# A change to a kernel

A Trainium2 kernel in Tile for eight cores. Each change is traced through the code before it is run; then its result is given, and at the end why.

## The inputs

From the reference program:

~~~python
D_MODEL = 1024
BATCH = 1
SEQ = 1024
DEPTH = 1
HEAD_DIM = 64
N_HEADS_A = 8
N_HEADS_B = 4
N_HEADS_MEM = 4
W_A = N_HEADS_A * HEAD_DIM
W_B = N_HEADS_B * HEAD_DIM
W_M = N_HEADS_MEM * HEAD_DIM
MIX_WIDTH = W_A + W_B + W_M
DILATED_PATTERNS = ((128, 1), (512, 4), (2048, 16))
N_IDX_HEADS = 8
IDX_DIM = 64
TOPK_MAX = 256
N_MEM = 256
Q_BLOCK = 128
RMS_EPS = 1e-6
SPLIT_SIZES = (W_A, W_A, W_A, W_B, HEAD_DIM, HEAD_DIM, W_M, MIX_WIDTH,
               N_IDX_HEADS * IDX_DIM, IDX_DIM, N_IDX_HEADS)
IN_COLS = W_A * 3 + W_B + 2 * HEAD_DIM + W_M + MIX_WIDTH + N_IDX_HEADS * IDX_DIM + IDX_DIM + N_IDX_HEADS
kernel_name = "hybrid_dilated_dsa_memory_block"
_drawn_inputs = setup_float32
def setup_float32(seed: int = 0) -> dict:
    key = jax.random.key(0)
    ks = jax.random.split(key, 8)
    f32 = jnp.float32
    x = jax.random.normal(ks[0], (BATCH, SEQ, D_MODEL), f32)
    mem = jax.random.normal(ks[1], (BATCH, N_MEM, D_MODEL), f32)
    g_in = 1.0 + 0.01 * jax.random.normal(ks[2], (DEPTH, D_MODEL), f32)
    g_mem = 1.0 + 0.01 * jax.random.normal(ks[3], (DEPTH, D_MODEL), f32)
    w_in = jax.random.normal(ks[4], (DEPTH, D_MODEL, IN_COLS), f32) * (D_MODEL ** -0.5)
    w_mem_kv = jax.random.normal(ks[5], (DEPTH, D_MODEL, 2 * W_M), f32) * (D_MODEL ** -0.5)
    w_out = jax.random.normal(ks[6], (DEPTH, MIX_WIDTH, D_MODEL), f32) * (MIX_WIDTH ** -0.5)
    g_final = 1.0 + 0.01 * jax.random.normal(ks[7], (D_MODEL,), f32)
    return {"x": x, "mem": mem, "g_in": g_in, "g_mem": g_mem, "w_in": w_in,
            "w_mem_kv": w_mem_kv, "w_out": w_out, "g_final": g_final}
def setup_float32(seed=0):
    import zlib
    import numpy as np
    out = dict(_drawn_inputs(seed))
    spreads = {}
    factors = {'g_in': 4.214, 'g_mem': 8.0, 'g_final': 5.722}
    for name, (base, spread) in spreads.items():
        noise = np.random.default_rng([zlib.crc32(name.encode()), seed]).standard_normal(out[name].shape)
        drawn = base * np.exp(spread * noise) if base else spread * noise
        out[name] = __import__('jax').numpy.asarray(drawn.astype(out[name].dtype))
    for name, factor in factors.items():
        out[name] = (out[name] * factor).astype(out[name].dtype)
    return out
def setup_inputs():
    return {k: jnp.asarray(v).astype(jnp.bfloat16) for k, v in setup_float32(0).items()}
~~~

## The kernel

This version passes the check below. Lines that stand in the diff are not repeated here, as marked.

~~~python
# ... lines 1 to 3 stand in the diff
from concourse.replica_groups import get_cc_xor_peer_info
BF = mybir.dt.bfloat16
FH = mybir.dt.float16
F32 = mybir.dt.float32
AF = mybir.ActivationFunctionType
OP = mybir.AluOpType
AX = mybir.AxisListType
GROUPS = [list(range(8))]
T = 1024
NIT = 7
NEG = -60000.0
def input_shard_spec():
    ax = ("core_a", "core_b", "hbm")
    return {"x": (None, ax, None), "mem": (None, ax, None)}
def _toeplitz():
    q = np.arange(128)[:, None]
    u = np.arange(1024)[None, :]
    d = q - u + 896
    m = ((d >= 0) & (d <= 128)).astype(int) + ((d >= 0) & (d <= 512) & (d % 4 == 0)) + ((d >= 0) & (d % 16 == 0))
    return np.where(m > 0, np.log(np.maximum(m, 1)), NEG).astype(np.float16)
def kernel(tc, ins, outs):
    nc = tc.nc
    x, mem, w, wkv, wo = ins["x"][0], ins["mem"][0], ins["w_in"][0], ins["w_mem_kv"][0], ins["w_out"][0]
    gin, gmem, gfin = ins["g_in"], ins["g_mem"], ins["g_final"]
    pid = nc.sync.partition_id()
    c_id = nc.inline_tensor(np.eye(128, dtype=np.float16), name="c_id")
    c_T = nc.inline_tensor(_toeplitz(), name="c_T")
    kr = np.stack([np.ones(T), np.arange(T)]).astype(np.float16)
    c_kr = nc.inline_tensor(kr, name="c_kr")
    qb = np.zeros((2, 4, 128), np.float16)
    for h in range(4):
        qb[1, h] = 2.0 ** (-2 * (h + 1))
    c_qb = nc.inline_tensor(qb, name="c_qb")
    qa = np.zeros((8, 2, T), np.float16)
    for h in range(8):
        qa[h, 1] = 2.0 ** (-(h + 1))
# ... lines 40 to 52 stand in the diff
        def small(shape=(128, 512), dt=F32):
            return psm.tile(list(shape), dt, name="small")
        def mm(out, lhsT, rhs, start, stop):
            nc.tensor.matmul(out, lhsT=lhsT, rhs=rhs, start=start, stop=stop)
        def after(load, inst):
# ... lines 58 to 111 stand in the diff
            nc.vector.tensor_tensor_reduce(out=junk[:, 512:1024], in0=src[:, 512:1024], in1=src[:, 512:1024], scale=1.0,
                                           scalar=1024 * 1e-6, op0=OP.mult, op1=OP.add, accum_out=ss[:, 1:2])
            ms = sb.tile([n, 1], F32, name=name + "_ms")
# ... lines 115 to 123 stand in the diff
                pt = small((128, 4, n), FH)
# ... lines 125 to 157 stand in the diff
        wIs = sb.tile([128, 8], F32, name="wIs")
        nc.vector.tensor_copy(wIs[:], ps[:, 0:8])
        diag = sb.tile([128, 8, 128], FH, name="diag")
        for h in range(8):
# ... lines 162 to 243 stand in the diff
        for k in range(8):
# ... lines 245 to 369 stand in the diff
        nc.vector.tensor_scalar(out=msy[:], in0=ssy[:, 0:1], scalar1=ssy[:, 1:2], scalar2=1.0 / 1024, op0=OP.add, op1=OP.mult)
# ... lines 371 to 395 stand in the diff
~~~

## The check

Each version is built for the chip and then run in the instruction-level simulator with its race detector on. The run must end, and the outputs must be finite and agree with the reference within bounds. A version can fail by a data race, a semaphore race, a deadlock, NaN or inf, wrong values, a read of memory that it has not written, or a refusal by the build. The simulator fills memory that was never written with NaN and refuses most reads of bytes that still belong to an earlier tile. Tile gives a tile its slot at its first write; tiles of one tag take their slots in the order in which the code first writes them, while other ready work may be reordered; a deadlock over slots is found when the kernel is built.

## Change 1, to the kernel above

~~~diff
--- before.py
+++ after.py
@@ -1,3 +1,4 @@
+from contextlib import ExitStack
 import numpy as np
 import concourse.bass as bass
 from concourse import mybir
@@ -40,13 +41,15 @@
     c_qa = nc.inline_tensor(qa, name="c_qa")
     tk = (np.arange(8)[:, None] * 128 + np.arange(128)[None]).astype(np.float32)[:, :, None]
     c_tok = nc.inline_tensor(tk, name="c_tok")
-    w3 = np.broadcast_to((3.0 ** -(np.arange(NIT) + 1.0))[None], (128, NIT)).astype(np.float32)
-    c_w3 = nc.inline_tensor(np.ascontiguousarray(np.concatenate([w3, 2 * w3, np.broadcast_to(np.arange(8.0)[None], (128, 8))], 1).astype(np.float32)), name="c_w3")
+    w3 = 3.0 ** -(np.arange(NIT + 1) + 1.0)
+    tab = np.concatenate([w3[:NIT], w3[1:] - w3[:NIT], 2 * w3[1:] - w3[:NIT], [2 * w3[0]], np.arange(8.0)])
+    c_w3 = nc.inline_tensor(np.tile(tab[None], (128, 1)).astype(np.float32), name="c_w3")
     with (
         tc.sbuf_pool(name="sb", bufs=1) as sb,
         tc.sbuf_pool(name="wk", bufs=3) as wk,
-        tc.psum_pool(name="pbig", bufs=3) as pbig,
-        tc.psum_pool(name="psm", bufs=2) as psm,
+        tc.psum_pool(name="pbig", bufs=2) as pbig,
+        tc.psum_pool(name="psm", bufs=4) as psm,
+        ExitStack() as es,
     ):
         def big(dt=F32):
             return pbig.tile([128, 1024], dt, name="big")
@@ -58,54 +61,68 @@
             tc.add_manual_dep(load.ins, inst.ins.name,
                               mybir.DependencyInfo(mybir.DependencyClass.Sync, mybir.DependencyReason.DATA),
                               reason="later load")
+        ET = mybir.EngineType
         wr = w.rearrange("(k p) c -> p k c", p=128)
         xo = sb.tile([128, 1024], BF, name="xo")
-        nc.sync.dma_start(out=xo[:], in_=x)
         ident = sb.tile([128, 128], FH, name="ident")
-        nc.sync.dma_start(out=ident[:], in_=c_id[:])
         g16 = sb.tile([16, 128], BF, name="g16")
-        nc.sync.dma_start(out=g16[0:8, :], in_=gin[0].rearrange("(k p) -> k p", p=128))
-        nc.sync.dma_start(out=g16[8:16, :], in_=gmem[0].rearrange("(k p) -> k p", p=128))
         wI = sb.tile([128, 8, 584], BF, name="wI")
-        nc.sync.dma_start(out=wI[:], in_=wr[:, :, 3200:3784])
         mo = sb.tile([32, 1024], BF, name="mo")
-        nc.sync.dma_start(out=mo[:], in_=mem)
         tok = sb.tile([128, 1], F32, name="tok")
-        nc.sync.dma_start(out=tok[:], in_=c_tok[bass.ds(pid, 1), :, :].rearrange("a p b -> (a p) b"))
-        w3t = sb.tile([128, 2 * NIT + 8], F32, name="w3t")
-        nc.sync.dma_start(out=w3t[:], in_=c_w3[:])
+        w3t = sb.tile([128, 3 * NIT + 9], F32, name="w3t")
+        wB = sb.tile([128, 8, 384], BF, name="wB")
         wA = sb.tile([128, 8, 4, 64], BF, name="wA")
-        for i, off in enumerate((0, 512, 1024, 2176)):
-            nc.sync.dma_start(out=wA[:, :, i, :], in_=wr[:, :, bass.ds(pid * 64 + off, 64)])
+        wM = sb.tile([128, 8, 256], BF, name="wM")
+        wKV = sb.tile([128, 8, 512], BF, name="wKV")
+        tmask = sb.tile([128, 1024], FH, name="tmask")
+        wG = sb.tile([128, 8, 512], BF, name="wG")
+        woT = sb.tile([128, 8, 1024], BF, name="woT")
+        gf = sb.tile([128, 1024], BF, name="gf")
         kA = sb.tile([66, 1024], FH, name="kA")
         kB = sb.tile([66, 1024], FH, name="kB")
         qA = sb.tile([66, 1024], FH, name="qA")
         qB = sb.tile([66, 4, 128], FH, name="qB")
-        nc.sync.dma_start(out=kA[64:66, :], in_=c_kr[:])
-        nc.sync.dma_start(out=kB[64:66, :], in_=c_kr[:])
-        nc.sync.dma_start(out=qA[64:66, :], in_=c_qa[bass.ds(pid, 1), :, :].rearrange("a p b -> (a p) b"))
-        nc.sync.dma_start(out=qB[64:66, :, :], in_=c_qb[:])
+        recv1 = sb.tile([128, 8, 128], FH, name="recv1")
+        hAll = sb.tile([128, 8, 8, 128], FH, name="hAll")
+        recv3 = sb.tile([128, 8, 322], FH, name="recv3")
+        rA = sb.tile([128, 8, 64], FH, name="rA")
+        yall = [sb.tile([128, 8, 256], BF, name=f"yall{c}") for c in range(4)]
+        for t in yall:
+            nc.vector.memset(t[:, 1:8, :], 0.0)
+        es.enter_context(tc.manual_schedule(engines={ET.PE, ET.Activation, ET.DVE, ET.Pool, ET.SP}))
+        cc = es.enter_context(tc.collective(
+            replica_groups=GROUPS, sems=8,
+            shared_outs=[recv1[:], hAll[:], recv3[:], rA[:]] + [t[:] for t in yall]))
+        sem = cc.sems
+        ld = nc.sync.dma_start
+        ld(out=xo[:], in_=x)
+        ld(out=ident[:], in_=c_id[:])
+        ld(out=g16[0:8, :], in_=gin[0].rearrange("(k p) -> k p", p=128))
+        ld(out=g16[8:16, :], in_=gmem[0].rearrange("(k p) -> k p", p=128))
+        ld(out=wI[:], in_=wr[:, :, 3200:3784])
+        ld(out=tok[:], in_=c_tok[bass.ds(pid, 1), :, :].rearrange("a p b -> (a p) b"))
+        ld(out=w3t[:], in_=c_w3[:])
+        ld(out=mo[:], in_=mem)
+        ld(out=wB[:], in_=wr[:, :, 1536:1920])
+        ld(out=kA[64:66, :], in_=c_kr[:])
+        ld(out=kB[64:66, :], in_=c_kr[:])
+        ld(out=qA[64:66, :], in_=c_qa[bass.ds(pid, 1), :, :].rearrange("a p b -> (a p) b"))
+        ld(out=qB[64:66, :, :], in_=c_qb[:])
         nhalf = sb.tile([128, 1], F32, name="nhalf")
         nc.gpsimd.memset(nhalf[:], -0.5)
         io = sb.tile([128, 1024], F32, name="io")
         nc.gpsimd.iota(io[:], pattern=[[1, 1024]], base=0, channel_multiplier=0, allow_small_or_imprecise_dtypes=True)
-        qM = sb.tile([65, 4, 128], FH, name="qM")
-        nc.gpsimd.memset(qM[64:65, :, :], 0.0)
-        kM = sb.tile([65, 4, 256], FH, name="kM")
-        nc.gpsimd.memset(kM[64:65, :, :], 1.0)
         vA = sb.tile([128, 8, 65], FH, name="vA")
         nc.gpsimd.memset(vA[:, :, 64:65], 2.0)
-        vB = sb.tile([128, 8, 65], FH, name="vB")
-        nc.gpsimd.memset(vB[:, :, 64:65], 2.0)
-        vM = sb.tile([128, 8, 65], FH, name="vM")
-        nc.gpsimd.memset(vM[:, :, 64:65], 2.0)
-        yall = sb.tile([128, 8, 1024], BF, name="yall")
-        nc.gpsimd.memset(yall[:], 0.0)
+        vM = sb.tile([128, 4, 2, 65], FH, name="vM")
+        nc.gpsimd.memset(vM[:, :, :, 64:65], 2.0)
+        send3 = sb.tile([128, 322], FH, name="send3")
+        nc.gpsimd.memset(send3[64:128, 0:128], 0.0)
+        nc.gpsimd.memset(send3[:, 192:194], 2.0)
         gp = small()
         mm(gp[:, 0:16], g16[:], ident[0:16, 0:16], True, True)
         g32 = sb.tile([128, 2, 8], F32, name="g32")
-        nc.vector.tensor_copy(g32[:].rearrange("p a b -> p (a b)"), gp[:, 0:16])
-        def norm_T(src, n, gsel, name):
+        def norm_stats(src, n, name):
             junk = sb.tile([n, 1024], BF, name=name + "_j")
             ss = sb.tile([n, 2], F32, name=name + "_ss")
             nc.scalar.activation(junk[:, 0:512], src[:, 0:512], AF.Square, accum_out=ss[:, 0:1])
@@ -115,9 +132,11 @@
             nc.vector.tensor_scalar(out=ms[:], in0=ss[:, 0:1], scalar1=ss[:, 1:2], scalar2=1.0 / 1024, op0=OP.add, op1=OP.mult)
             r = sb.tile([n, 1], F32, name=name + "_r")
             nc.gpsimd.tensor_tensor(out=r[:], in0=ms[:], in1=nhalf[0:n, :], op=OP.pow)
+            return r
+        def norm_T(src, r, n, gsel, name):
             xn = sb.tile([n, 1024], FH, name=name + "_xn")
             hT = sb.tile([128, 8, n], FH, name=name + "_hT")
-            last = None
+            pts = []
             for half in range(2):
                 hs = slice(half * 512, half * 512 + 512)
                 nc.vector.tensor_scalar(out=xn[:, hs], in0=src[:, hs], scalar1=r[:, 0:1], scalar2=None, op0=OP.mult)
@@ -125,33 +144,31 @@
                 for k in range(4):
                     kk = half * 4 + k
                     nc.tensor.transpose(pt[:, k, :], xn[:, kk * 128:(kk + 1) * 128], ident[0:n, 0:n])
-                last = nc.vector.tensor_tensor(
-                    out=hT[:, half * 4:half * 4 + 4, :], in0=pt[:],
-                    in1=g32[:, gsel, half * 4:half * 4 + 4].unsqueeze(2).to_broadcast([128, 4, n]), op=OP.mult)
-            return hT, last
-        hT, _ = norm_T(xo, 128, 0, "x")
+                pts.append(pt)
+            nc.vector.tensor_tensor(out=hT[:, 0:4, :], in0=pts[0][:],
+                                    in1=g32[:, gsel, 0:4].unsqueeze(2).to_broadcast([128, 4, n]), op=OP.mult)
+            for k in range(4):
+                nc.scalar.activation(hT[:, 4 + k, :], pts[1][:, k, :], AF.Copy, scale=g32[:, gsel, 4 + k:5 + k])
+            return hT
+        rx = norm_stats(xo, 128, "x")
+        nc.vector.tensor_copy(g32[:].rearrange("p a b -> p (a b)"), gp[:, 0:16])
+        hT = norm_T(xo, rx, 128, 0, "x")
         send1 = sb.tile([128, 128], FH, name="send1")
         ps = small()
         for k in range(8):
             mm(ps[0:64, 0:128], wI[:, k, 512:576], hT[:, k, :], k == 0, k == 7)
         nc.scalar.copy(send1[0:64, :], ps[0:64, 0:128])
         ev = nc.vector.tensor_copy(send1[64:128, :], ps[0:64, 0:128])
-        recv1 = sb.tile([128, 8, 128], FH, name="recv1")
-        with tc.collective(replica_groups=GROUPS, shared_outs=[recv1[:]], sems=1) as cc:
-            (s1,) = cc.sems
-            inc = cc.remote_dma_broadcast_einops(recv1[:], send1[:], remote_sem=s1, repeat="R p f -> S p R f")
-            cc.wait_inc(s1, inc, acquire=[recv1[:]])
-        hAll = sb.tile([128, 8, 8, 128], FH, name="hAll")
-        with tc.collective(replica_groups=GROUPS, shared_outs=[hAll[:]], sems=1) as cc:
-            (s2,) = cc.sems
-            inc = cc.remote_dma_broadcast_einops(hAll[:], hT[:], remote_sem=s2, repeat="R p k f -> S p R k f")
-            cc.wait_inc(s2, inc, acquire=[hAll[:]])
+        inc = cc.remote_dma_broadcast_einops(recv1[:], send1[:], remote_sem=sem[0], repeat="R p f -> S p R f")
+        cc.wait_inc(sem[0], inc, acquire=[recv1[:]])
+        inc = cc.remote_dma_broadcast_einops(hAll[:], hT[:], remote_sem=sem[1], repeat="R p k f -> S p R k f")
+        cc.wait_inc(sem[1], inc, acquire=[hAll[:]])
         qI = sb.tile([128, 4, 128], FH, name="qI")
         for t in range(4):
             ps = small()
             for k in range(8):
                 mm(ps[:, 0:128], wI[:, k, t * 128:(t + 1) * 128], hT[:, k, :], k == 0, k == 7)
-            nc.scalar.activation(qI[:, t, :], ps[:, 0:128], AF.Copy, scale=0.125)
+            evq = nc.scalar.activation(qI[:, t, :], ps[:, 0:128], AF.Copy, scale=0.125)
         ps = small()
         for k in range(8):
             mm(ps[:, 0:8], hT[:, k, :], wI[:, k, 576:584], k == 0, k == 7)
@@ -162,82 +179,16 @@
             nc.vector.tensor_scalar(out=diag[:, h, :], in0=ident[:], scalar1=wIs[:, h:h + 1], scalar2=None, op0=OP.mult)
         caus = sb.tile([128, 1024], F32, name="caus")
         nc.vector.tensor_scalar(out=caus[:], in0=io[:], scalar1=tok[:, 0:1], scalar2=-1e30, op0=OP.is_gt, op1=OP.mult)
-        wB = sb.tile([128, 8, 640], BF, name="wB")
-        d = nc.sync.dma_start(out=wB[:], in_=wr[:, :, 1536:2176])
-        after(d, ev)
-        wkvr = wkv.rearrange("(k p) c -> p k c", p=128)
-        wKV = sb.tile([128, 8, 512], BF, name="wKV")
-        after(nc.sync.dma_start(out=wKV[:], in_=wkvr), ev)
-        tmask = sb.tile([128, 1024], FH, name="tmask")
-        after(nc.sync.dma_start(out=tmask[:], in_=c_T[:]), ev)
-        wG = sb.tile([128, 8, 512], BF, name="wG")
-        after(nc.sync.dma_start(out=wG[:], in_=wr[:, :, 2688:3200]), ev)
-        woT = sb.tile([128, 8, 1024], BF, name="woT")
-        after(nc.sync.dma_start(out=woT[:], in_=wo.rearrange("(k p) c -> p k c", p=128)), ev)
-        gf = sb.tile([128, 1024], BF, name="gf")
-        after(nc.sync.dma_start(out=gf[:], in_=gfin[:].unsqueeze(0).to_broadcast([128, 1024])), ev)
-        score = big()
-        for h in range(8):
-            lg = big()
-            po = (h % 2) * 64
-            for c in range(2):
-                mm(lg[:, c * 512:(c + 1) * 512], qI[po:po + 64, h // 2, :], recv1[po:po + 64, c * 4:(c + 1) * 4, :], True, True)
-            rl = wk.tile([128, 1024], FH, name="rl")
-            if h % 2 == 0:
-                nc.scalar.activation(rl[:], lg[:], AF.Relu)
-            else:
-                nc.vector.tensor_scalar(out=rl[:], in0=lg[:], scalar1=0.0, scalar2=None, op0=OP.max)
-            for c in range(2):
-                mm(score[:, c * 512:(c + 1) * 512], diag[:, h, :], rl[:, c * 512:(c + 1) * 512], h == 0, h == 7)
-        amax = sb.tile([128, 1], F32, name="amax")
-        nc.vector.tensor_reduce(out=amax[:], in_=score[:], axis=AX.X, op=OP.max, apply_absolute_value=True)
-        W = sb.tile([128, 2], F32, name="W")
-        nc.vector.tensor_scalar(out=W[:, 0:1], in0=amax[:], scalar1=2.002, scalar2=1e-20, op0=OP.mult, op1=OP.add)
-        nc.vector.tensor_scalar(out=W[:, 1:2], in0=W[:, 0:1], scalar1=0.5, scalar2=None, op0=OP.mult)
-        ssb = sb.tile([128, 1024], F32, name="ssb")
-        nc.vector.scalar_tensor_tensor(out=ssb[:], in0=score[:], scalar=W[:, 1:2], in1=caus[:], op0=OP.add, op1=OP.add)
-        wt = sb.tile([128, 2 * NIT], F32, name="wt")
-        nc.vector.tensor_scalar(out=wt[:], in0=w3t[:, 0:2 * NIT], scalar1=W[:, 0:1], scalar2=None, op0=OP.mult)
-        lo = wk.tile([128, 1], F32, name="lo")
-        nc.vector.memset(lo[:], 0.0)
-        jd = sb.tile([128, 1024], BF, name="jd")
-        ja = sb.tile([128, 1024], BF, name="ja")
-        for i in range(NIT):
-            p1 = wk.tile([128, 1], F32, name="p1")
-            np2 = wk.tile([128, 1], F32, name="np2")
-            nc.vector.scalar_tensor_tensor(out=np2[:], in0=lo[:], scalar=-1.0, in1=wt[:, NIT + i:NIT + i + 1], op0=OP.mult, op1=OP.subtract)
-            nc.vector.tensor_tensor(out=p1[:], in0=lo[:], in1=wt[:, i:i + 1], op=OP.add)
-            c2 = wk.tile([128, 1], F32, name="c2")
-            nc.scalar.activation(ja[:], ssb[:], AF.Sign, bias=np2[:, 0:1], scale=1.0, accum_out=c2[:])
-            c1 = wk.tile([128, 1], F32, name="c1")
-            nc.vector.tensor_scalar(out=jd[:], in0=ssb[:], scalar1=p1[:, 0:1], scalar2=None, op0=OP.is_ge, op1=OP.add, accum_out=c1[:])
-            a1 = wk.tile([128, 1], F32, name="a1")
-            nc.vector.scalar_tensor_tensor(out=a1[:], in0=c1[:], scalar=255.5, in1=wt[:, i:i + 1], op0=OP.is_ge, op1=OP.mult)
-            a2 = wk.tile([128, 1], F32, name="a2")
-            nc.vector.scalar_tensor_tensor(out=a2[:], in0=c2[:], scalar=-512.5, in1=wt[:, i:i + 1], op0=OP.is_ge, op1=OP.mult)
-            lo2 = wk.tile([128, 1], F32, name="lo")
-            nc.vector.scalar_tensor_tensor(out=lo2[:], in0=a1[:], scalar=a2[:, 0:1], in1=lo[:], op0=OP.add, op1=OP.add)
-            lo = lo2
-        hi = sb.tile([128, 1], F32, name="hi")
-        nc.vector.tensor_tensor(out=hi[:], in0=lo[:], in1=wt[:, NIT - 1:NIT], op=OP.add)
-        below = sb.tile([128, 1024], F32, name="below")
-        nlow = sb.tile([128, 1], F32, name="nlow")
-        nhi = sb.tile([128, 1], F32, name="nhi")
-        nc.vector.tensor_scalar(out=nhi[:], in0=hi[:], scalar1=-1.0, scalar2=None, op0=OP.mult)
-        nc.scalar.activation(ja[:], ssb[:], AF.Sign, bias=nhi[:, 0:1], scale=1.0, accum_out=nlow[:])
-        nc.vector.scalar_tensor_tensor(out=below[:], in0=ssb[:], scalar=hi[:, 0:1], in1=ssb[:], op0=OP.is_lt, op1=OP.mult)
-        top = sb.tile([128, 8], F32, name="top")
-        nc.vector.max(out=top[:], in_=below[:])
-        rk = sb.tile([128, 1], F32, name="rk")
-        nc.vector.tensor_scalar(out=rk[:], in0=nlow[:], scalar1=-0.5, scalar2=-256.0 - 1.0, op0=OP.mult, op1=OP.add)
-        oh = sb.tile([128, 8], F32, name="oh")
-        th = sb.tile([128, 1], F32, name="th")
-        nc.vector.scalar_tensor_tensor(out=oh[:], in0=w3t[:, 2 * NIT:2 * NIT + 8], scalar=rk[:, 0:1], in1=top[:], op0=OP.is_equal, op1=OP.mult, accum_out=th[:])
-        nc.vector.tensor_tensor(out=th[:], in0=th[:], in1=lo[:], op=OP.max)
-        sel = sb.tile([128, 1024], FH, name="sel")
-        nc.vector.tensor_scalar(out=sel[:], in0=ssb[:], scalar1=th[:, 0:1], scalar2=NEG, op0=OP.is_lt, op1=OP.mult)
-        send3 = sb.tile([128, 320], FH, name="send3")
-        nc.gpsimd.memset(send3[64:128, 192:320], 0.0)
+        first = ld(out=wKV[:], in_=wkv.rearrange("(k p) c -> p k c", p=128))
+        after(first, evq)
+        for i, off in enumerate((0, 512, 1024, 2176)):
+            ld(out=wA[:, :, i, :], in_=wr[:, :, bass.ds(pid * 64 + off, 64)])
+        ld(out=wG[:], in_=wr[:, :, 2688:3200])
+        ld(out=wM[:], in_=wr[:, :, 1920:2176])
+        ld(out=tmask[:], in_=c_T[:])
+        ld(out=woT[:], in_=wo.rearrange("(k p) c -> p k c", p=128))
+        ld(out=gf[:], in_=gfin[:].unsqueeze(0).to_broadcast([128, 1024]))
+        rm = norm_stats(mo, 32, "m")
         ps = small()
         for k in range(8):
             mm(ps[0:64, 0:128], wB[:, k, 256:320], hT[:, k, :], k == 0, k == 7)
@@ -245,125 +196,253 @@
             mm(ps[:, 128:192], hT[:, k, :], wB[:, k, 320:384], k == 0, k == 7)
         nc.scalar.copy(send3[0:64, 0:128], ps[0:64, 0:128])
         nc.scalar.copy(send3[:, 128:192], ps[:, 128:192])
-        mT, _ = norm_T(mo, 32, 1, "m")
+        ps = small()
+        for t in range(2):
+            for k in range(8):
+                mm(ps[:, t * 128:(t + 1) * 128], wB[:, k, t * 128:(t + 1) * 128], hT[:, k, :], k == 0, k == 7)
+        dv = qB[0:64, :, :].rearrange("p (t a) f -> p t a f", a=2)
+        for a in range(2):
+            nc.scalar.activation(dv[:, :, a, :], ps[a * 64:a * 64 + 64, 0:256].rearrange("p (t f) -> p t f", t=2), AF.Copy, scale=0.125)
+        mT = norm_T(mo, rm, 32, 1, "m")
+        score = [small(), small()]
+        rls = {}
+        def lgt(t):
+            pr, c = t // 2, t % 2
+            lg = big()
+            for a in range(2):
+                mm(lg[:, a * 512:(a + 1) * 512], qI[a * 64:a * 64 + 64, pr, :], recv1[a * 64:a * 64 + 64, c * 4:(c + 1) * 4, :], True, True)
+            rl = wk.tile([128, 1024], FH, name="rl")
+            if t in (1, 3, 5):
+                nc.vector.tensor_scalar(out=rl[:], in0=lg[:], scalar1=0.0, scalar2=None, op0=OP.max)
+            else:
+                nc.scalar.activation(rl[:], lg[:], AF.Relu)
+            rls[t] = rl
+        def acc(t):
+            pr, c = t // 2, t % 2
+            for a in range(2):
+                h = pr * 2 + a
+                mm(score[c][:], diag[:, h, :], rls[t][:, a * 512:(a + 1) * 512], h == 0, h == 7)
+        for t in range(10):
+            if t < 8:
+                lgt(t)
+            if t >= 2:
+                acc(t - 2)
         ps = small()
         for j in range(4):
             for k in range(8):
                 mm(ps[:, j * 32:(j + 1) * 32], wKV[:, k, j * 128:(j + 1) * 128], mT[:, k, :], k == 0, k == 7)
-        for h in range(4):
-            hp = slice((h % 2) * 64, (h % 2) * 64 + 64)
-            nc.scalar.copy(send3[64:128, h * 32:(h + 1) * 32], ps[hp, (h // 2) * 32:(h // 2) * 32 + 32])
-            nc.scalar.copy(send3[0:64, 192 + h * 32:192 + (h + 1) * 32], ps[hp, 64 + (h // 2) * 32:64 + (h // 2) * 32 + 32])
-        recv3 = sb.tile([128, 8, 320], FH, name="recv3")
-        with tc.collective(replica_groups=GROUPS, shared_outs=[recv3[:]], sems=1) as cc:
-            (s3,) = cc.sems
-            inc = cc.remote_dma_broadcast_einops(recv3[:], send3[:], remote_sem=s3, repeat="R p f -> S p R f")
-            cc.wait_inc(s3, inc, acquire=[recv3[:]])
-        for (dst, off) in ((qB, 0), (qM, 384)):
-            ps = small()
-            for t in range(2):
-                for k in range(8):
-                    mm(ps[:, t * 128:(t + 1) * 128], wB[:, k, off + t * 128:off + (t + 1) * 128], hT[:, k, :], k == 0, k == 7)
-            dv = dst[0:64, :, :].rearrange("p (t a) f -> p t a f", a=2)
-            for a in range(2):
-                nc.scalar.activation(dv[:, :, a, :], ps[a * 64:a * 64 + 64, 0:256].rearrange("p (t f) -> p t f", t=2), AF.Copy, scale=0.125)
-        def silu2(dst, src, n):
-            t1 = wk.tile([128, 512], FH, name="th1")
-            nc.scalar.activation(t1[:, 0:n], src, AF.Tanh, scale=0.5)
-            nc.vector.scalar_tensor_tensor(out=dst, in0=t1[:, 0:n], scalar=1.0, in1=src, op0=OP.add, op1=OP.mult)
+        nc.scalar.copy(send3[:, 194:322], ps[:, 0:128])
+        inc = cc.remote_dma_broadcast_einops(recv3[:], send3[:], remote_sem=sem[2], repeat="R p f -> S p R f")
+        cc.wait_inc(sem[2], inc, acquire=[recv3[:]])
+        am = sb.tile([128, 2], F32, name="am")
+        for c in range(2):
+            nc.vector.tensor_reduce(out=am[:, c:c + 1], in_=score[c][:], axis=AX.X, op=OP.max, apply_absolute_value=True)
+        W = sb.tile([128, 1], F32, name="W")
+        nc.vector.tensor_scalar(out=W[:], in0=am[:, 0:1], scalar1=am[:, 1:2], scalar2=1.001, op0=OP.max, op1=OP.mult)
+        ssb = sb.tile([128, 1024], F32, name="ssb")
+        wt = sb.tile([128, 3 * NIT + 1], F32, name="wt")
+        nc.vector.tensor_scalar(out=wt[:], in0=w3t[:, 0:3 * NIT + 1], scalar1=W[:, 0:1], scalar2=2.0, op0=OP.mult, op1=OP.mult)
+        for c in range(2):
+            cs = slice(c * 512, (c + 1) * 512)
+            nc.vector.scalar_tensor_tensor(out=ssb[:, cs], in0=score[c][:], scalar=W[:, 0:1], in1=caus[:, cs], op0=OP.add, op1=OP.add)
+        gA = sb.tile([128, 8, 64], FH, name="gA")
         gs = sb.tile([128, 512], FH, name="gs")
-        ps = small()
-        for k in range(8):
-            mm(ps[:], hT[:, k, :], wG[:, k, :], k == 0, k == 7)
-        silu2(gs[:], ps[:], 512)
-        nc.gpsimd.tensor_copy(kB[0:64, :].rearrange("p (r f) -> p r f", r=8), recv3[0:64, :, 0:128])
-        nc.gpsimd.tensor_copy(vB[:, :, 0:64], recv3[:, :, 128:192])
-        vMT = sb.tile([64, 4, 256], FH, name="vMT")
-        nc.scalar.copy(kM[0:64, :, :].rearrange("p h (r f) -> p h r f", r=8), recv3[64:128, :, 0:128].rearrange("p r (h f) -> p h r f", h=4))
-        nc.gpsimd.tensor_copy(vMT[:].rearrange("p h (r f) -> p h r f", r=8), recv3[0:64, :, 192:320].rearrange("p r (h f) -> p h r f", h=4))
-        pt = small((128, 8, 64), FH)
-        for h in range(4):
-            for b in range(2):
-                nc.tensor.transpose(pt[:, h * 2 + b, :], vMT[:, h, b * 128:(b + 1) * 128], ident[0:64, 0:64])
-        nc.scalar.copy(vM[:, :, 0:64], pt[:])
-        gA = sb.tile([128, 8, 64], FH, name="gA")
+        qM = sb.tile([128, 2, 128], FH, name="qM")
+        vMT = sb.tile([128, 2, 256], FH, name="vMT")
         wqk = wA[:].rearrange("p k a c -> p k (a c)")
-        for c in range(2):
+        def f_qk(c):
             ps = small()
             for k in range(8):
                 mm(ps[:], wqk[:, k, 0:128], hAll[:, c * 4:(c + 1) * 4, k, :], k == 0, k == 7)
             nc.scalar.activation(qA[0:64, c * 512:(c + 1) * 512], ps[0:64, :], AF.Copy, scale=0.125)
             nc.scalar.copy(kA[0:64, c * 512:(c + 1) * 512], ps[64:128, :])
-        for c in range(2):
+        def f_v(c):
             ps = small((128, 4, 128))
             for b in range(4):
                 for k in range(8):
                     mm(ps[:, b, :], hAll[:, c * 4 + b, k, :], wqk[:, k, 128:256], k == 0, k == 7)
+            t1 = wk.tile([128, 4, 64], FH, name="th2")
             nc.scalar.copy(vA[:, c * 4:(c + 1) * 4, 0:64], ps[:, :, 0:64])
-            t1 = wk.tile([128, 4, 64], FH, name="th2")
             nc.scalar.activation(t1[:], ps[:, :, 64:128], AF.Tanh, scale=0.5)
-            nc.vector.scalar_tensor_tensor(out=gA[:, c * 4:(c + 1) * 4, :], in0=t1[:], scalar=1.0, in1=ps[:, :, 64:128], op0=OP.add, op1=OP.mult)
-        def unit(q, kk, K, nb, v, mask, gate, dst):
-            n = nb * 128
+            return lambda: nc.vector.scalar_tensor_tensor(out=gA[:, c * 4:(c + 1) * 4, :], in0=t1[:], scalar=1.0, in1=ps[:, :, 64:128], op0=OP.add, op1=OP.mult)
+        def f_gate():
+            ps = small()
+            for k in range(8):
+                mm(ps[:], hT[:, k, :], wG[:, k, :], k == 0, k == 7)
+            t1 = wk.tile([128, 512], FH, name="th1")
+            nc.scalar.activation(t1[:], ps[:], AF.Tanh, scale=0.5)
+            return lambda: nc.vector.scalar_tensor_tensor(out=gs[:], in0=t1[:], scalar=1.0, in1=ps[:], op0=OP.add, op1=OP.mult)
+        def f_m():
+            ps = small()
+            for t in range(2):
+                for k in range(8):
+                    mm(ps[:, t * 128:(t + 1) * 128], wM[:, k, t * 128:(t + 1) * 128], hT[:, k, :], k == 0, k == 7)
+            nc.scalar.activation(qM[:].rearrange("p t f -> p (t f)"), ps[:, 0:256], AF.Copy, scale=0.125)
+            nc.gpsimd.tensor_copy(kB[0:64, :].rearrange("p (r f) -> p r f", r=8), recv3[0:64, :, 0:128])
+            nc.gpsimd.tensor_copy(vMT[:].rearrange("p t (r f) -> p t r f", r=8), recv3[:, :, 258:322].rearrange("p r (t f) -> p t r f", t=2))
+            pt = small((128, 4, 128), FH)
+            for t in range(2):
+                for b in range(2):
+                    nc.tensor.transpose(pt[:, t * 2 + b, :], vMT[:, t, b * 128:(b + 1) * 128], ident[:])
+            for b in range(2):
+                nc.scalar.copy(vM[:, :, b, 0:64].rearrange("p (t a) f -> p t a f", a=2),
+                               pt[:, :, :].rearrange("p (t b) (a f) -> p t b a f", b=2, a=2)[:, :, b])
+        oBM = sb.tile([128, 512], FH, name="oBM")
+        oA = sb.tile([128, 8, 64], FH, name="oA")
+        seq = [("A", i) for i in range(8)] + [("M", 0)] + [("B", i) for i in range(4)]
+        st = {}
+        def u_S(j):
+            kind, i = seq[j]
             S = big()
-            for c0 in range(0, n, 512):
-                c1 = min(n, c0 + 512)
-                mm(S[:, c0:c1], q[0:K], kk[0:K, c0:c1], True, True)
-            nm = wk.tile([128, 1], FH, name="nm")
-            if mask is not None:
-                mx = wk.tile([128, 1], F32, name="mx")
-                junk = wk.tile([128, 1024], BF, name="ju")
-                nc.vector.tensor_tensor_reduce(out=junk[:, 0:n], in0=S[:, 0:n], in1=mask, scale=1.0, scalar=-3e38,
-                                               op0=OP.add, op1=OP.max, accum_out=mx[:])
-                nc.vector.tensor_scalar(out=nm[:], in0=mx[:], scalar1=-1.0, scalar2=None, op0=OP.mult)
+            P = wk.tile([128, 1024], FH, name="P")
+            if kind == "M":
+                for h in range(4):
+                    hp = slice((h % 2) * 64, (h % 2) * 64 + 64)
+                    co = 194 + (h // 2) * 32
+                    mm(S[:, (h // 2) * 256 + (h % 2) * 512:(h // 2) * 256 + (h % 2) * 512 + 256], qM[hp, h // 2, :], recv3[hp, :, co:co + 32], True, True)
+                nm = wk.tile([128, 4], F32, name="nm4")
+                nc.vector.tensor_reduce(out=nm[:], in_=S[:].rearrange("p (h m) -> p h m", h=4), axis=AX.X, op=OP.max, negate=True)
+                for s in range(4):
+                    nc.scalar.activation(P[:, s * 256:(s + 1) * 256], S[:, s * 256:(s + 1) * 256], AF.Exp, bias=nm[:, s:s + 1], scale=1.0)
+                nb = 8
             else:
-                with nc.allow_low_precision(reason="softmax shift"):
-                    nc.vector.tensor_reduce(out=nm[:], in_=S[:, 0:n], axis=AX.X, op=OP.max, negate=True)
-            row = small()
-            mm(row[64:65, 0:128], nm[:, 0:1], ident[:], True, True)
-            nc.scalar.copy(q[64:65], row[64:65, 0:128])
-            ST = big()
+                if kind == "A":
+                    q, kk, nb, mask = qA[:, i * 128:(i + 1) * 128], kA, i + 1, tmask[:, 1024 - (i + 1) * 128:1024]
+                else:
+                    q, kk, nb, mask = qB[:, i, :], kB, 8, sel[:]
+                n = nb * 128
+                for c0 in range(0, n, 512):
+                    c1 = min(n, c0 + 512)
+                    mm(S[:, c0:c1], q, kk[:, c0:c1], True, True)
+                nm = wk.tile([128, 1], F32, name="nm")
+                sm = wk.tile([128, 1024], F32, name="sm")
+                nc.vector.tensor_tensor_reduce(out=sm[:, 0:n], in0=S[:, 0:n], in1=mask, scale=-1.0, scalar=3e38,
+                                               op0=OP.add, op1=OP.min, accum_out=nm[:])
+                nc.scalar.activation(P[:, 0:n], sm[:, 0:n], AF.Exp, bias=nm[:, 0:1], scale=-1.0)
+            st[j] = (P, nb)
+        def u_T(j):
+            P, nb = st[j]
+            pt = small((128, 8, 128), FH)
             for b in range(nb):
-                mm(ST[:, b * 128:(b + 1) * 128], kk[0:K, b * 128:(b + 1) * 128], q[0:K], True, mask is None)
-                if mask is not None:
-                    mm(ST[:, b * 128:(b + 1) * 128], mask[:, b * 128:(b + 1) * 128], ident[:], False, True)
-            P = wk.tile([128, 1024], FH, name="P")
-            nc.scalar.activation(P[:, 0:n], ST[:, 0:n], AF.Exp)
-            O = small()
-            for b in range(nb):
-                mm(O[:, 0:65], P[:, b * 128:(b + 1) * 128], v[:, b, :], b == 0, b == nb - 1)
-            rl = wk.tile([128, 1], F32, name="rl_")
-            nc.vector.reciprocal(rl[:], O[:, 64:65])
-            nc.vector.scalar_tensor_tensor(out=dst, in0=O[:, 0:64], scalar=rl[:, 0:1], in1=gate, op0=OP.mult, op1=OP.mult)
-        oBM = sb.tile([128, 512], FH, name="oBM")
-        for h in range(4):
-            unit(qB[:, h, :], kB, 66, 8, vB, sel[:], gs[:, h * 64:(h + 1) * 64], oBM[:, h * 64:(h + 1) * 64])
-        for h in range(4):
-            hs = slice(256 + h * 64, 256 + (h + 1) * 64)
-            unit(qM[:, h, :], kM[:, h, :], 65, 2, vM[:, 2 * h:2 * h + 2, :], None, gs[:, hs], oBM[:, hs])
-        oA = sb.tile([128, 8, 64], FH, name="oA")
-        for i in range(8):
-            n = (i + 1) * 128
-            unit(qA[:, i * 128:(i + 1) * 128], kA, 66, i + 1, vA, tmask[:, 1024 - n:1024], gA[:, i, :], oA[:, i, :])
-        rA = sb.tile([128, 8, 64], FH, name="rA")
-        with tc.collective(replica_groups=GROUPS, shared_outs=[rA[:]], sems=1) as cc:
-            (s4,) = cc.sems
-            inc = cc.remote_dma_broadcast_einops(rA[:], oA[:], remote_sem=s4, rearrange="R p S f -> S p R f")
-            cc.wait_inc(s4, inc, acquire=[rA[:]])
+                nc.tensor.transpose(pt[:, b, :], P[:, b * 128:(b + 1) * 128], ident[:])
+            PT = wk.tile([128, 8, 128], FH, name="PT")
+            nc.scalar.copy(PT[:, 0:nb, :], pt[:, 0:nb, :])
+            st[j] = (PT, nb)
+        Os = {}
+        def u_PV(j):
+            kind, i = seq[j]
+            PT, nb = st[j]
+            if kind == "M" or i % 4 == 0:
+                O = small((128, 4, 65))
+                Os[0] = O
+            O = Os[0]
+            if kind == "M":
+                for s in range(4):
+                    h = (s % 2) * 2 + s // 2
+                    for b in range(2):
+                        mm(O[:, h, :], PT[:, s * 2 + b, :], vM[:, h, b, :], b == 0, b == 1)
+            else:
+                for b in range(nb):
+                    v = vA[:, b, :] if kind == "A" else recv3[:, b, 128:193]
+                    mm(O[:, i % 4, :], PT[:, b, :], v, b == 0, b == nb - 1)
+            if kind == "M" or i % 4 == 3:
+                if kind == "A":
+                    gate, dst = gA[:, i - 3:i + 1, :], oA[:, i - 3:i + 1, :]
+                else:
+                    o = 256 if kind == "M" else 0
+                    gate = gs[:, o:o + 256].rearrange("p (h f) -> p h f", h=4)
+                    dst = oBM[:, o:o + 256].rearrange("p (h f) -> p h f", h=4)
+                rl = wk.tile([128, 4, 1], F32, name="rl_")
+                nc.vector.reciprocal(rl[:], O[:, :, 64:65])
+                on = wk.tile([128, 4, 64], FH, name="on")
+                nc.vector.tensor_tensor(out=on[:], in0=O[:, :, 0:64], in1=rl[:].to_broadcast([128, 4, 64]), op=OP.mult)
+                nc.vector.tensor_tensor(out=dst, in0=on[:], in1=gate, op=OP.mult)
+        def step(j):
+            if j < len(seq):
+                u_S(j)
+            if 0 <= j - 1 < len(seq):
+                u_T(j - 1)
+            if 0 <= j - 2 < len(seq):
+                u_PV(j - 2)
+        jd = sb.tile([128, 1024], BF, name="jd")
+        ja = sb.tile([128, 1024], BF, name="ja")
+        p1, p2 = wt[:, 0:1], wt[:, 3 * NIT:3 * NIT + 1]
+        fill = [lambda: f_qk(0), lambda: f_qk(1), lambda: f_v(0), lambda: f_v(1), f_gate, f_m]
+        lo = None
+        for i in range(NIT):
+            c2 = wk.tile([128, 1], F32, name="c2")
+            nc.scalar.activation(ja[:], ssb[:], AF.Sign, bias=p2, scale=-1.0, accum_out=c2[:])
+            c1 = wk.tile([128, 1], F32, name="c1")
+            nc.vector.tensor_scalar(out=jd[:], in0=ssb[:], scalar1=p1, scalar2=None, op0=OP.is_ge, op1=OP.add, accum_out=c1[:])
+            late = fill[i]() if i < len(fill) else None
+            wi = wt[:, i:i + 1]
+            q1 = wk.tile([128, 1], F32, name="q1")
+            q2 = wk.tile([128, 1], F32, name="q2")
+            if i < NIT - 1:
+                nc.vector.tensor_tensor(out=q2[:], in0=p1, in1=wt[:, 2 * NIT + i:2 * NIT + i + 1], op=OP.add)
+                nc.vector.tensor_tensor(out=q1[:], in0=p1, in1=wt[:, NIT + i:NIT + i + 1], op=OP.add)
+            else:
+                nc.vector.tensor_tensor(out=q1[:], in0=p1, in1=wi, op=OP.subtract)
+                nc.vector.tensor_copy(q2[:], p1)
+            a1 = wk.tile([128, 1], F32, name="a1")
+            nc.vector.tensor_scalar(out=a1[:], in0=c1[:], scalar1=255.5, scalar2=wi, op0=OP.is_ge, op1=OP.mult)
+            a2 = wk.tile([128, 1], F32, name="a2")
+            nc.vector.tensor_scalar(out=a2[:], in0=c2[:], scalar1=512.5, scalar2=wi, op0=OP.is_le, op1=OP.mult)
+            n1 = wk.tile([128, 1], F32, name="n1")
+            n2 = wk.tile([128, 1], F32, name="n2")
+            nc.vector.scalar_tensor_tensor(out=n2[:], in0=a1[:], scalar=a2[:, 0:1], in1=q2[:], op0=OP.add, op1=OP.add)
+            nc.vector.scalar_tensor_tensor(out=n1[:], in0=a1[:], scalar=a2[:, 0:1], in1=q1[:], op0=OP.add, op1=OP.add)
+            p1, p2 = n1[:, 0:1], n2[:, 0:1]
+            if late is not None:
+                late()
+        lo, hi = p1, p2
+        below = sb.tile([128, 1024], F32, name="below")
+        nlt = sb.tile([128, 1], F32, name="nlt")
+        nc.scalar.activation(ja[:], ssb[:], AF.Sign, bias=hi, scale=-1.0, accum_out=nlt[:])
+        nc.vector.scalar_tensor_tensor(out=below[:], in0=ssb[:], scalar=hi, in1=ssb[:], op0=OP.is_lt, op1=OP.mult)
+        step(0)
+        step(1)
+        top = sb.tile([128, 8], F32, name="top")
+        nc.vector.max(out=top[:], in_=below[:])
+        rk = sb.tile([128, 1], F32, name="rk")
+        nc.vector.tensor_scalar(out=rk[:], in0=nlt[:], scalar1=0.5, scalar2=-257.0, op0=OP.mult, op1=OP.add)
+        oh = sb.tile([128, 8], F32, name="oh")
+        th = sb.tile([128, 1], F32, name="th")
+        nc.vector.scalar_tensor_tensor(out=oh[:], in0=w3t[:, 3 * NIT + 1:3 * NIT + 9], scalar=rk[:, 0:1], in1=top[:], op0=OP.is_equal, op1=OP.mult, accum_out=th[:])
+        nc.vector.tensor_tensor(out=th[:], in0=th[:], in1=lo, op=OP.max)
+        sel = sb.tile([128, 1024], FH, name="sel")
+        nc.vector.tensor_scalar(out=sel[:], in0=ssb[:], scalar1=th[:, 0:1], scalar2=NEG, op0=OP.is_lt, op1=OP.mult)
+        for j in range(2, 10):
+            step(j)
+        inc = cc.remote_dma_broadcast_einops(rA[:], oA[:], remote_sem=sem[3], rearrange="R p S f -> S p R f")
+        cc.wait_inc(sem[3], inc, acquire=[rA[:]])
+        for j in range(10, 13):
+            step(j)
         oT = sb.tile([128, 8, 128], FH, name="oT")
-        rAf = rA[:].rearrange("p r f -> p (r f)")
-        for (src, base) in ((rAf, 0), (oBM[:], 4)):
-            pt = small((128, 4, 128), FH)
-            for j in range(4):
+        y = big()
+        def tr(dst, src, n):
+            pt = small((128, n, 128), FH)
+            for j in range(n):
                 nc.tensor.transpose(pt[:, j, :], src[:, j * 128:(j + 1) * 128], ident[:])
-            nc.vector.tensor_copy(oT[:, base:base + 4, :], pt[:])
-        y = big()
+            nc.scalar.copy(dst, pt[:])
+        for c in range(2):
+            mm(y[:, c * 512:(c + 1) * 512], ident[:], xo[:, c * 512:(c + 1) * 512], True, False)
+        step(13)
+        tr(oT[:, 6:8, :], oBM[:, 256:512], 2)
+        tr(oT[:, 0:4, :], rA[:].rearrange("p r f -> p (r f)"), 4)
+        for j in (6, 7):
+            for c in range(2):
+                mm(y[:, c * 512:(c + 1) * 512], oT[:, j, :], woT[:, j, c * 512:(c + 1) * 512], False, False)
+        step(14)
+        for j in (0, 1, 2, 3):
+            for c in range(2):
+                mm(y[:, c * 512:(c + 1) * 512], oT[:, j, :], woT[:, j, c * 512:(c + 1) * 512], False, False)
+        tr(oT[:, 4:6, :], oBM[:, 0:256], 2)
         ssy = sb.tile([128, 2], F32, name="ssy")
         jy = sb.tile([128, 1024], BF, name="jy")
         for c in range(2):
             cs = slice(c * 512, (c + 1) * 512)
-            mm(y[:, cs], ident[:], xo[:, cs], True, False)
-            for j in (6, 7, 0, 1, 2, 3, 4, 5):
+            for j in (4, 5):
                 mm(y[:, cs], oT[:, j, :], woT[:, j, cs], False, j == 5)
             nc.scalar.activation(jy[:, cs], y[:, cs], AF.Square, accum_out=ssy[:, c:c + 1])
         msy = sb.tile([128, 1], F32, name="msy")
@@ -371,25 +450,27 @@
         nc.vector.tensor_scalar(out=msy[:], in0=msy[:], scalar1=1e-6, scalar2=None, op0=OP.add)
         ry = sb.tile([128, 1], F32, name="ry")
         nc.gpsimd.tensor_tensor(out=ry[:], in0=msy[:], in1=nhalf[:], op=OP.pow)
-        yo = sb.tile([128, 1024], BF, name="yo")
-        for c in range(2):
-            cs = slice(c * 512, (c + 1) * 512)
-            nc.vector.scalar_tensor_tensor(out=yo[:, cs], in0=y[:, cs], scalar=ry[:, 0:1], in1=gf[:, cs], op0=OP.mult, op1=OP.mult)
-        with tc.collective(replica_groups=GROUPS, shared_outs=[yall[:]], sems=1) as cc:
-            (s5,) = cc.sems
-            for arm in tc.SwitchCoreId([mybir.EngineType.Pool], n=128):
-                rank = arm.logical % 8
-                base = arm.logical - rank
-                if rank:
-                    peer = get_cc_xor_peer_info(arm.logical, rank, node_id_4=arm.node_id_4)
-                    cc.remote_dma(yall[:, rank, :], yo[:], remote_sem=s5, pid=peer.peer_pid,
+        yo = [sb.tile([128, 256], BF, name=f"yo{c}") for c in range(4)]
+        for c in range(4):
+            cs = slice(c * 256, (c + 1) * 256)
+            nc.vector.scalar_tensor_tensor(out=yo[c][:], in0=y[:, cs], scalar=ry[:, 0:1], in1=gf[:, cs], op0=OP.mult, op1=OP.mult)
+        for arm in tc.SwitchCoreId([ET.Pool], n=128):
+            rank = arm.logical % 8
+            base = arm.logical - rank
+            if rank:
+                peer = get_cc_xor_peer_info(arm.logical, rank, node_id_4=arm.node_id_4)
+                for c in range(4):
+                    cc.remote_dma(yall[c][:, rank, :], yo[c][:], remote_sem=sem[4 + c], pid=peer.peer_pid,
                                   routing_id=peer.peer_routing_id, dma_engine_mask=peer.peer_dma_mask)
-                else:
-                    cc.wait_entry_barrier(synchronizes=[yall[:]])
-                    tot = 0
-                    for r in range(1, 8):
-                        tot += bin(get_cc_xor_peer_info(base + r, r, node_id_4=arm.node_id_4).peer_dma_mask).count("1")
-                    cc.wait_inc(s5, tot, acquire=[yall[:]])
+            else:
+                cc.wait_entry_barrier(synchronizes=[t[:] for t in yall])
+                tot = 0
+                for r in range(1, 8):
+                    tot += bin(get_cc_xor_peer_info(base + r, r, node_id_4=arm.node_id_4).peer_dma_mask).count("1")
+                for c in range(4):
+                    cc.wait_inc(sem[4 + c], tot, acquire=[yall[c][:]])
         ov = outs[0][0].rearrange("(r p) c -> p r c", p=128)
-        nc.sync.dma_start(out=ov[:, 0, :], in_=yo[:])
-        nc.sync.dma_start(out=ov[:, 1:8, :], in_=yall[:, 1:8, :])
+        for c in range(4):
+            ld(out=ov[:, 0, c * 256:(c + 1) * 256], in_=yo[c][:])
+        for c in range(4):
+            ld(out=ov[:, 1:8, c * 256:(c + 1) * 256], in_=yall[c][:, 1:8, :])
~~~

### Trace

1. The hunks in order.
- Import of `ExitStack`; table `c_w3` rebuilt with 3·NIT+9 columns.
- Pools: `big` goes to 2 slots of 2 banks, `small` to 4 slots of 1 bank.
- Loads regrouped under `tc.manual_schedule`; one collective with 8 semaphores; `yall` and `yo` split in four.
- `norm_T` split into stats and transpose; half of the `hT` evacuation goes to ScalarE.
- Scores run per pair and column half; ternary search rewritten; six fillers added.
- Attention runs as a pipeline `u_S`, `u_T`, `u_PV`; the softmax maximum goes in as an Exp bias.
- `y` accumulates in pieces; the tail uses `sem[4 + c]`.

2. Space. PSUM: 2·2 + 4·1 = 8 banks, exactly full. SBUF: the `sb` tiles come to about 165,300 bytes per partition (woT 16384, hAll 16384, yall 16384, wI 9344, wKV and wG 8192 each, and so on). One `wk` set is rl 2048, th1 1024, th2 512, P 2048, sm 4096, PT 2048, on 512 and eleven tiny tags at 32, which is 12640; three sets are 37920. The total of about 203,200 stays under the usable space of about 208 KiB by more than 9 KiB.

3. Can `small` run out in program order? `gp` is freed by the `g32` copy, which comes before `pts[0]` and `pts[1]` are read. The two `score` tiles get slots at `acc(0)` and `acc(1)`, after the `mT` transposes are emitted. The `wKV` tile is a third. The scores are freed by the two `ssb` instructions, emitted before any filler. A filler holds one or two tiles, and its `late()` read comes in the same iteration. In the pipeline `O` lives from step 2 to step 5, and each `u_T` adds one short `pt`. Four slots suffice.

4. `big`: `lgt(t)` reuses the slot of t−2, whose relu was emitted two trips before. `S(12)` is written at step 12, then `y` takes the slot of `S(11)`. Step 13 has `j < len(seq)` false for 13, so no further `S` asks for a slot.

5. `wk` rotation. `rl` for t=3 takes the slot of t=0, freed by `acc(0)` at trip 2; at t=7 it takes that of t=4, freed at trip 6. `P` is read one step later and `PT` one step later, so three slots cover them. `n1` of trip i is last read in trip i+1, or after the loop as `lo`.

6. In-order queues: can Pool's waits close a cycle? Taking the waits to sit on Pool, its order is the `x` power, send 0, wait, send 1, wait, `rm` power, send 2, wait, filler copies, send 3, wait, `ry`. Send 2 needs `send3`, whose last copy needs the scores (`recv1`, already waited) and `mT` (`rm`, already issued). Send 3 needs `oA`, complete when `u_PV(7)` runs at step 9, before the call. SP blocks on `evq`, which needs only `wI`, `hT` and PE, all fed by earlier loads. No cycle appears.

7. Ternary table. wt column 0 is 2W/3 and column 3·NIT is 4W/3. Trip 0: `q1` = p1 + w1 − w0 and `q2` = p1 + 2w1 − w0; adding a1 + a2 gives new lo + w1 and lo + 2w1. A middle trip is the same. The last trip gives `lo` = p1 − w6 + a1 + a2 and `hi` = lo + w6. The Sign sum at scale −1 is 1024 − 2·above, and above ≥ 256 means ≤ 512, matching `is_le` 512.5. `rk` = 0.5·nlt − 257 = 255 − above, the right index. The rank constants sit at 3·NIT+1 to 3·NIT+9, the slice read.

8. Softmax shift. `sm` takes −(S + mask), with scale read as applied after op0; the printed lines show only scale 1.0 elsewhere, so this rests on the reading. Then `nm` = −max, and Exp with scale −1 gives S + mask − max. Row 64 of `qA` and `qB` is loaded as zeros and no longer overwritten, so the `kr` ones add nothing.

9. Memory heads. Head h writes column (h//2)·256 + (h%2)·512, so slots s = 0..3 hold heads 0, 2, 1, 3; `h = (s % 2) * 2 + s // 2` gives the same. Could the two row tiles meet in one bank? Heads on partitions 0–63 use bank 0 and those on 64–127 bank 1. In `lgt`, half `a` likewise keeps its own bank. The Trainium skill's PSUM page forbids different row tiles of one tiling mode in one bank × quadrant at the same time, which these columns avoid.

10. Shared banks for accumulation. `O` holds four groups in one bank, each with start true. That page says the flag clears bits of the whole bank, not data. Group i finishes all its `b` matmuls before group i+1 starts, so no open sum is lost. `y` starts once per bank with the residual and continues with start false; the transposes between go to other tiles.

11. Bytes of `send3`: rows 64–127 of 0:128 are zeroed, rows 0–63 copied; 128:192 copied; 192:194 set to 2.0; 194:322 copied. `recv3[:, b, 128:193]` therefore ends in the 2.0 column, which cancels the doubled gate. `258:322` is the value part, j = 2 and 3. `wB` ends at 1920 where `wM` begins, matching the sizes 256 + 64 + 64.

12. Operands. `activation(..., AF.Copy, scale=g32[...])` uses a [128,1] scale, which the Trainium skill's ScalarE page admits; whether Copy has a builder restriction is not shown. GpSimd touches only SBUF. `nm`, `nm4` and `am` are fp32, so the removed low-precision permission is not missed. PE transposes write FH from FH.

13. Tail. Each `yall` tile has columns 1:8 memset before the collective opens, so cores with no incoming data still read written bytes. Each quarter has its own semaphore, and rank 0 waits on each for the same total as before. Could the peers' writes meet the memset? `wait_entry_barrier(synchronizes=...)` and `shared_outs` name all four tiles. A second use of the entry barrier in one collective is the least certain builder matter; nothing printed shows a refusal.

14. Output heads: `rA` gives oT 0–3, oBM 0:256 gives 4–5, 256:512 gives 6–7. M is complete at step 10 and B at step 14, each before its `tr`. The `woT` rows agree.

15. Weighing. No fault follows from the printed lines. The riskiest new access is the single collective's remote write into `yall[c]` beside its memset, closed by the `shared_outs` list opened after the memsets. The forecast is a pass, with residual doubt over builder rules for the scheduled collective and the reduce scale.

Verdict before the run: it passes the check (chance of passing: 77 in 100).

### Result

The version passed the check.

## Why change 1 passed

A near version read memory that it had not written, or went out of bounds:

~~~text
concourse.bass_interp.WorkerFailure: Worker process crashed during simulation: 2 (exit code 1), 3 (exit code 1), 4 (exit code 1), 6 (exit code 1), 7 (exit code 1)
Worker 2 raised RuntimeError: Attempt to read data for sbuf tensor yall0_131 (id: 29) accessed memory that's uninitialized
(The other workers' errors are in this exception's `raised`, and on stderr.)
~~~

From that version to this one:

~~~diff
--- before.py
+++ after.py
@@ -88,4 +88,6 @@
         rA = sb.tile([128, 8, 64], FH, name="rA")
         yall = [sb.tile([128, 8, 256], BF, name=f"yall{c}") for c in range(4)]
+        for t in yall:
+            nc.vector.memset(t[:, 1:8, :], 0.0)
         es.enter_context(tc.manual_schedule(engines={ET.PE, ET.Activation, ET.DVE, ET.Pool, ET.SP}))
         cc = es.enter_context(tc.collective(
~~~

The near version broke in the tail. Every core runs `ld(out=ov[:, 1:8, c * 256:(c + 1) * 256], in_=yall[c][:, 1:8, :])`, but remote data reaches `yall` only on the core whose `rank` is 0. On the other cores nothing else writes blocks 1 to 7. The added lines `for t in yall:` / `nc.vector.memset(t[:, 1:8, :], 0.0)` write exactly the bytes that these stores read.

Without them, workers 2, 3, 4, 6 and 7 crashed; worker 2's message names `yall0_131` as uninitialized. The message names no instruction, but these stores are the only reads of `yall` in the code. The deciding rule, that a read of never-written memory is refused, comes from the message and the stated check.

In the kernel before the change, `nc.gpsimd.memset(yall[:], 0.0)` did this work. The change removes that line together with the single `yall` tile, so the four new tiles needed their own fill.

The fill also must not land on arriving data. It stands before `tc.collective` opens with these tiles in `shared_outs`. On rank 0 the stores wait for each count through `acquire=[yall[c][:]]`.

On a chip. No chip run of this version is shown, and a pass in the simulator leaves that open.

The trace in hindsight. The forecast was right. Step 13 decided it: it names the memset of blocks 1:8 and the cores with no incoming data, which is what the near version lacked.

Step 6 is false in its Pool order, "send 0, wait, send 1, wait": a default `cc.wait_inc` itself executes nothing and holds no engine; later accesses of the `acquire=` buffers wait. Its finding of no cycle stands.

The slots, banks, table columns and byte totals recount correctly.

Step 8 rested on a guess about where `scale=-1.0` applies, and step 12 left AF.Copy with a tensor scale open. The correct outputs settle both for the simulator. Step 13's doubt about the builder and the entry barrier is settled for the build.

To carry over. When a receive buffer is split or renamed and its old fill is removed, check that each new tile is written on the cores that receive nothing before the store that all cores run, and that the fill comes before remote writes may arrive.
